# A change to a kernel

A Trainium2 kernel in raw Bass. Each change is traced through the code before it is run; then its result is given, and at the end why.

## The inputs

From the reference program:

~~~python
D_MODEL = 2048
BATCH = 1
SEQ = 256
DEPTH = 2
GRID_W = 64
CTX_LEN = 256
EPS = 1e-6
HEAD_DIM = 128
A_WIDTH = D_MODEL // 2
A_CH = 128
A_GROUPS = A_WIDTH // A_CH
CHUNK = 128
B_HEADS = (D_MODEL // 2) // HEAD_DIM
B_KV_HEADS = max(1, B_HEADS // 4)
B_GROUP = B_HEADS // B_KV_HEADS
B_Q_W = B_HEADS * HEAD_DIM
B_KV_W = B_KV_HEADS * HEAD_DIM
Q_BLOCK = 128
ROPE_THETA = 10000.0
AXIS_DIM = HEAD_DIM // 2
AB_SPLITS = (A_WIDTH, 2 * A_WIDTH, 3 * A_WIDTH, 3 * A_WIDTH + B_Q_W,
             3 * A_WIDTH + B_Q_W + B_KV_W, 3 * A_WIDTH + B_Q_W + 2 * B_KV_W)
AB_IN_W = 3 * A_WIDTH + 2 * B_Q_W + 2 * B_KV_W
AB_OUT_W = A_WIDTH + B_Q_W
DN_K_HEADS = D_MODEL // HEAD_DIM
DN_V_HEADS = 2 * DN_K_HEADS
DN_K_W = DN_K_HEADS * HEAD_DIM
DN_V_W = DN_V_HEADS * HEAD_DIM
DN_QKV_W = 2 * DN_K_W + DN_V_W
DN_IN_W = DN_QKV_W + DN_V_W + 4 * DN_V_HEADS
DN_CHUNK = 64
CONV_K = 5
kernel_name = 'hybrid_prefix_gmlp_gqa_gdn'
F32 = jnp.float32
_drawn_inputs = setup_inputs
def setup_inputs(seed: int = 0) -> dict:
    key = jax.random.key(seed)
    ks = jax.random.split(key, 20)
    n_even = (DEPTH + 1) // 2
    n_odd = DEPTH // 2
    def nrm(k, shape, scale):
        return jax.random.normal(k, shape, F32) * scale
    dt = jnp.exp(jax.random.uniform(ks[16], (n_odd, 2, DN_V_HEADS), F32,
                                    math.log(1e-3), math.log(1e-1)))
    return {
        'x': nrm(ks[0], (BATCH, SEQ, D_MODEL), 1.0),
        'c': nrm(ks[1], (BATCH, D_MODEL), 1.0),
        'ctx': nrm(ks[2], (BATCH, CTX_LEN, D_MODEL), 1.0),
        'c_ctx': nrm(ks[3], (D_MODEL,), 1.0),
        'norm_w': 1.0 + nrm(ks[4], (DEPTH, D_MODEL), 0.02),
        'ada_w': nrm(ks[5], (DEPTH, D_MODEL, 3 * D_MODEL), 0.5 * D_MODEL ** -0.5),
        'ada_b': nrm(ks[6], (DEPTH, 3 * D_MODEL), 0.02),
        'ab_w_in': nrm(ks[7], (n_even, D_MODEL, AB_IN_W), D_MODEL ** -0.5),
        'ab_w_out': nrm(ks[8], (n_even, AB_OUT_W, D_MODEL), AB_OUT_W ** -0.5),
        'sgu_w': nrm(ks[9], (n_even, A_GROUPS, CHUNK, CHUNK), CHUNK ** -0.5),
        'sgu_b': nrm(ks[10], (n_even, A_GROUPS, CHUNK), 0.02),
        'q_norm_w': 1.0 + nrm(ks[11], (n_even, HEAD_DIM), 0.02),
        'k_norm_w': 1.0 + nrm(ks[12], (n_even, HEAD_DIM), 0.02),
        'dn_w_in': nrm(ks[13], (n_odd, D_MODEL, DN_IN_W), D_MODEL ** -0.5),
        'dn_conv_w': nrm(ks[14], (n_odd, CONV_K, DN_QKV_W), CONV_K ** -0.5),
        'dn_a_log': jnp.log(jax.random.uniform(ks[15], (n_odd, 2, DN_V_HEADS), F32, 1.0, 16.0)),
        'dn_dt_bias': dt + jnp.log(-jnp.expm1(-dt)),
        'dn_norm_w': 1.0 + nrm(ks[17], (n_odd, HEAD_DIM), 0.02),
        'dn_w_out': nrm(ks[18], (n_odd, DN_V_W, D_MODEL), DN_V_W ** -0.5),
        'final_norm_w': 1.0 + nrm(ks[19], (D_MODEL,), 0.02),
    }
def setup_inputs(seed=0):
    import zlib
    import numpy as np
    out = dict(_drawn_inputs(seed))
    spreads = {}
    factors = {'norm_w': 7.126,
     'ada_b': 2.78,
     'sgu_b': 8.0,
     'q_norm_w': 8.0,
     'k_norm_w': 8.0,
     'dn_norm_w': 8.0,
     'final_norm_w': 2.912}
    for name, (base, spread) in spreads.items():
        noise = np.random.default_rng([zlib.crc32(name.encode()), seed]).standard_normal(out[name].shape)
        drawn = base * np.exp(spread * noise) if base else spread * noise
        out[name] = jnp.asarray(drawn.astype(out[name].dtype))
    for name, factor in factors.items():
        out[name] = (out[name] * factor).astype(out[name].dtype)
    return out
~~~

## The kernel

This version passes the check below. Parts that the changes do not touch are left out, as marked.

~~~python
from contextlib import ExitStack
import numpy as np
import concourse.bass as bass
from concourse import mybir
F32 = mybir.dt.float32
F32R = mybir.dt.float32r
U8 = mybir.dt.uint8
ALU = mybir.AluOpType
ACT = mybir.ActivationFunctionType
AX = mybir.AxisListType.X
P = 128
D = 2048
KT = D // P
SEG = 256
T = 2 * SEG
NT = T // P
HD = 128
HALF = 8
AW = D // 2
GROUPS = AW // P
QH = (D // 2) // HD
KVH = QH // 4
KH = D // HD
VH = 2 * KH
LEVELS = 7
B = 32
# ... lines 27 to 29 left out
SCALE = HD ** -0.5
RAW = 4
RING = 6
# ... lines 33 to 71 stand in the diff
MIXC = [("ws", GROUPS * P), ("cos", SEG), ("sin", SEG), ("rot", P)]
def offsets(table):
    out, n = {}, 0
# ... lines 75 to 78 left out
SO, NSMALL = offsets(SMALL)
MO, NMIX = offsets(MIXC)
class Chain:
    def __init__(self, eng, sem):
        self.eng, self.sem, self.n = eng, sem, 0
    def link(self, ins):
# ... lines 85 to 91 stand in the diff
            return ctx.enter_context(nc.sbuf_tensor(name, shape, dt))
        used = {}
        def sem(name):
            if name not in used:
                used[name] = ctx.enter_context(nc.semaphore(name))
            return used[name]
        hh = sb("hh", [P, KT * T], F32R)
        hl = sb("hl", [P, KT * T], F32R)
        raw = sb("raw", [P, RAW, HALF * P])
        wh = sb("wh", [P, SPLIT, HALF * P], F32R)
        wl = sb("wl", [P, SPLIT, HALF * P], F32R)
        sm = sb("sm", [P, NSMALL])
        mk = sb("mk", [P, NMASK], U8)
        ones = sb("ones", [P, P])
        mod = sb("mod", [P, 2 * 3 * KT, 2])
        affa = sb("affa", [P, KT, 2])
        eps = sb("eps", [P, 2])
        def smc(name):
            return sm[:, SO[name][0]:SO[name][1]]
        scope = ExitStack()
        count = [0]
        def cut(width, dt=F32):
            count[0] += 1
            return scope.enter_context(nc.sbuf_tensor(f"scratch{count[0]}", [P, width], dt))[:, :]
        ident = smc("ident")
        hhv = hh[:, :].rearrange("p (k t) -> p k t", t=T)
        hlv = hl[:, :].rearrange("p (k t) -> p k t", t=T)
# ... lines 119 to 129 stand in the diff
        n_sq = [cut(T), cut(T)]
        n_acc = cut(T)
        n_rinv = cut(T)
        n_full = [cut(T), cut(T)]
        n_t = [cut(T), cut(T)]
        def norm_t(layer, k):
            return xres[:, k % 8, :] if layer else n_t[k % 2]
        def norm_full(layer, k):
            return xres[:, 8 + k % 8, :] if layer else n_full[k % 2]
# ... lines 139 to 144 stand in the diff
        vva = cut(KVH * T)
        a_sq = cut(T)
# ... lines 147 to 175 left out
        PFall, VNall, SRall = [cut(NT * T) for _ in range(3)]
# ... lines 177 to 188 left out
        acc = [cut(T), cut(T)]
# ... lines 190 to 206 left out
        def col(kind, h, t, u):
            n = kind * 16 + t * 4 + u
            return ckb[h % 2][:, n:n + 1]
        def coef(kind, h, t):
            n = kind * 16 + t * 4
            return cfb[h % 2][:, n:n + 4].rearrange("p (u o) -> p u o", o=1).to_broadcast([P, 4, P])
# ... lines 213 to 218 left out
        def over4(ap):
            return ap.rearrange("p (o n) -> p o n", o=1).to_broadcast([P, 4, P])
        def each_v(ap):
            return ap.rearrange("p (d o n) -> p d o n", o=1, n=P).to_broadcast([P, 2, 2, P])
# ... lines 223 to 226 left out
        def first(dr, half):
            return 2 * half + dr
        def last(dr, half):
            return 2 * half + 1 - dr
        def halfs(n):
            return slice(2 * n * B, 2 * (n + 1) * B)
# ... lines 233 to 238 left out
        pb = [ctx.enter_context(nc.psum_tensor(f"bank{i}", [P, T], F32)) for i in range(8)]
        PA, PB = pb[0], pb[1]
        base_bank = [pb[2 + g][:, :].rearrange("p (m s n) -> p m s n", s=2, n=B) for g in range(2)]
# ... lines 242 to 259 stand in the diff
                eng.wait_ge(sem("front_done"), h - SPLIT + 1)
            eng.activation(fh[h % SPLIT], ring[ring_slot("half", h)], ACT.Copy).then_inc(sem("front_hi"), 1)
        def front_split_lo(eng, h):
            eng.wait_ge(sem("front_hi"), h + 1)
            eng.tensor_tensor(fl[h % SPLIT], ring[ring_slot("half", h)], fh[h % SPLIT].bitcast(F32), ALU.subtract)\
               .then_inc(sem("front_lo"), 1)
# ... lines 266 to 284 left out
        def wait_lo(eng, s):
            o = s - NDELTA
            if lo_by_dve(s):
                eng.wait_ge(sem("rear_lo_dve"), o // 2 + 1)
            else:
                eng.wait_ge(sem("rear_lo"), s + 1 if o < 0 else NDELTA + o // 2 + 1)
        def rear_load(eng, s, src):
            if s >= RAW:
                wait_lo(eng, s - RAW)
            eng.dma_start(raw[:, s % RAW, :], src).then_inc(sem(f"rear_in{s % RAW}"), 16)
        def rear_split_hi(eng, s):
            eng.wait_ge(sem(f"rear_in{s % RAW}"), (s // RAW + 1) * 16)
            o = s - NDELTA
            if o >= 5:
                eng.wait_ge(sem("rear_done"), s - 4)
            elif o >= SPLIT:
                eng.wait_ge(sem("ylo_ready"), KH)
            elif s >= SPLIT:
                eng.wait_ge(sem("rear_done"), s - SPLIT + 1)
            eng.activation(buffers(s)[0], raw[:, s % RAW, :], ACT.Copy).then_inc(sem("rear_hi"), 1)
        def rear_split_lo(eng, s):
            eng.wait_ge(sem("rear_hi"), s + 1)
            eng.tensor_tensor(buffers(s)[1], raw[:, s % RAW, :], buffers(s)[0].bitcast(F32), ALU.subtract)\
               .then_inc(sem("rear_lo_dve" if lo_by_dve(s) else "rear_lo"), 1)
        @block.sync
        def _(sp):
            sp.dma_start(sm[:, :], small).then_inc(sem("small_in"), 16)
            sp.dma_start(mbuf, xT).then_inc(sem("x_in"), 16)
# ... lines 313 to 320 stand in the diff
            for a in range(NEARLY):
                ada_loads(a, 0, 8)
                for h in SOONER.get(a, ()):
                    half_loads(w_in0, 0, h, h + 1)
            half_loads(w_in0, 0, 3, RING)
# ... lines 326 to 347 stand in the diff
            sp.wait_ge(sem("x1_ready"), 2 * KT)
            sp.dma_start(keep_x1, xv[:, :, SEG:T]).then_inc(sem("x1_kept"), 16)
            for s in range(2, 10):
                rear_load(sp, s, w_in1[s, :, :])
            def grow_load(h):
                if h >= 2:
                    sp.wait_ge(sem("w6_made"), h - 1)
                sp.dma_start(CTb[h % 2], keep_g[h:h + 1, :].to_broadcast([P, NT * T])).then_inc(sem(f"grow_in{h % 2}"), 16)
            def y_store(h):
                sp.wait_ge(sem("ylo_ready"), h + 1)
                sp.dma_start(keep_y[0, h, :, :], yh.bitcast(F32)).then_inc(sem("y_kept"), 16)
                sp.dma_start(keep_y[1, h, :, :], yl.bitcast(F32)).then_inc(sem("y_kept"), 16)
            sp.wait_ge(sem("gt_copied"), 1)
            for t in range(NT):
                for dr in range(2):
                    p0 = (t % 2) * 2 * VH + dr * VH
                    dst = keep_g.rearrange("i (t d v n) -> i t d v n", t=NT, d=2, v=2)[:, t, dr, :, :]
# ... lines 365 to 367 left out
            for i in range(KH):
                base = 10 + 12 * i
                if i < KH - 1:
                    rear_load(sp, base, w_in1[base, :, :])
                    rear_load(sp, base + 1, w_in1[base + 1, :, :])
                    grow_load(i + 1)
                    for s in range(base + 2, base + 8):
                        rear_load(sp, s, w_in1[s, :, :])
                    if i:
                        y_store(i - 1)
                    for s in range(base + 8, base + 12):
                        rear_load(sp, s, w_in1[s, :, :])
# ... lines 380 to 387 left out
            for h in range(KH - 1):
                back = sem("g_kept" if h < KH // 2 else "y_back")
                sp.dma_start(hh[:, h * T:(h + 1) * T].bitcast(F32), keep_y[0, h, :, :]).then_inc(back, 16)
                sp.dma_start(hl[:, h * T:(h + 1) * T].bitcast(F32), keep_y[1, h, :, :]).then_inc(back, 16)
            sp.wait_ge(sem("ylo_ready"), KH)
            sp.wait_ge(sem("x1_kept"), 16)
            sp.dma_start(x1, keep_x1).then_inc(sem("x1_back"), 16)
# ... lines 395 to 408 left out
        def _(pe):
            def ada(a, first, last, bank):
                for e in range(first, last):
                    ring_wait(pe, "mod", 8 * a + e)
                    unit = ring[ring_slot("mod", 8 * a + e)]
                    for b in range(2):
                        k = 2 * e + b
                        q = 32 * (k % 4)
                        done = pe.matmul(bank[q:q + 32, :], silc[:, 32 * k:32 * k + 32], unit[:, b * T:(b + 1) * T],
                                         start=(k < 4), stop=(k >= KT - 4))
                    done.then_inc(sem("ada_done"), 1)
            def ada_sum(a, bank):
                pe.wait_ge(sem("rows_ready"), a + 1)
                for m in range(4):
                    done = pe.matmul(bank[:, 2 * m:2 * m + 2], mrow[a % 2][:, m * P:(m + 1) * P], smc("pick"),
                                     start=True, stop=True)
                done.then_inc(sem("ada_summed"), 1)
# ... lines 426 to 428 left out
            def front_half(h, ps, first, last, ready=None, part=None):
                pe.wait_ge(sem("front_lo"), h + 1)
                w, r = fh[h % SPLIT], fl[h % SPLIT]
                for k in range(HALF):
                    kk = (h % 2 if part is None else part) * HALF + k
                    if ready:
                        pe.wait_ge(sem(ready), kk + 1)
                    pe.matmul(ps, w[:, k * P:(k + 1) * P], hhv[:, kk, :], start=first and k == 0, stop=False)
                    pe.matmul(ps, w[:, k * P:(k + 1) * P], hlv[:, kk, :], start=False, stop=False)
                    done = pe.matmul(ps, r[:, k * P:(k + 1) * P], hhv[:, kk, :], start=False,
                                     stop=last and k == HALF - 1)
                done.then_inc(sem("front_done"), 1)
            def front_tile(h, ps, ready=None):
                front_half(h, ps, True, False, ready)
                front_half(h + 1, ps, False, True, ready)
# ... lines 444 to 446 left out
            for a in range(NEARLY):
                if a >= 2:
                    pe.wait_ge(sem("mod_added"), a - 1)
# ... lines 450 to 471 left out
            def vv_turn(g):
                pe.wait_ge(sem("kv_copied"), KVH + g + 1)
# ... lines 474 to 477 left out
            front_half(2, pb[0][:, :], False, True, "h_lo", 1)
            front_half(3, pb[1][:, :], False, True, None, 1)
            pe.wait_ge(sem("mod_added"), NEARLY)
# ... lines 481 to 488 left out
            def attend(n):
                kv = n // (GROUPS // KVH)
# ... lines 491 to 493 left out
                for s in range(2):
                    pe.matmul(pb[7][:, 0:SEG], vva[:, kv * T + s * P:kv * T + (s + 1) * P],
                              a_pt[:, s * SEG:(s + 1) * SEG], start=(s == 0), stop=(s == 1))
                for s in range(NT):
                    done = pe.matmul(pb[7][:, SEG:T], vva[:, kv * T + s * P:kv * T + (s + 1) * P],
# ... lines 499 to 505 stand in the diff
                if n:
# ... lines 507 to 526 stand in the diff
                if n:
                    pe.wait_ge(sem("a_merged"), n)
                else:
                    pe.wait_ge(sem("vv_ready"), KVH)
# ... lines 531 to 540 stand in the diff
                    done = pe.matmul(dst, a_q[:, t * P:(t + 1) * P],
                                     kTa[:, kv * T:kv * T + (SEG if t < 2 else T)], start=True, stop=True)
                done.then_inc(sem("scored"), 1)
                pe.wait_ge(sem("vn_ready"), n + 1)
                for t in range(NT):
                    done = pe.matmul(pb[5][:, t * P:(t + 1) * P], a_vn[:, t * P:(t + 1) * P],
# ... lines 547 to 555 stand in the diff
                        done = pe.transpose(pb[6][:, s * SEG + t * P:s * SEG + (t + 1) * P],
                                            a_p[:, t * SEG + s * P:t * SEG + (s + 1) * P], ident)
# ... lines 558 to 565 left out
            attend(GROUPS - 1)
            for t in range(KT):
                if t >= 4:
                    pe.wait_ge(sem("x1_ready"), 2 * (t - 3))
                front_tile(HOUT + 2 * t, pb[OBANK[t % 4]][:, :], "merged_lo" if t == 0 else None)
            square_sum(1)
            def products(s, k0, k1, ps, t0, t1, first, last, ready=None):
                w, r = buffers(s)
                for k in range(k0, k1):
                    kk = (s % 2) * HALF + k
                    if ready:
                        pe.wait_ge(sem(ready), KT + kk + 1)
                    pe.matmul(ps, w[:, k * P:(k + 1) * P], hhv[:, kk, t0:t1], start=first and k == k0, stop=False)
# ... lines 579 to 581 left out
                if k1 == HALF:
# ... lines 583 to 960 left out
        def _(act):
# ... lines 962 to 984 left out
            def ada_rows(a, bank):
                act.wait_ge(sem("ada_done"), 8 * (a + 1))
                if a >= 2:
                    act.wait_ge(sem("ada_summed"), a - 1)
                act.activation(mrow[a % 2], bank[:, :], ACT.Copy).then_inc(sem("rows_ready"), 1)
            act.wait_ge(sem("small_in"), 16)
            act.wait_ge(sem("consts"), 4)
            act.activation(silc.rearrange("p (k n) -> p k n", n=32)[:, :, 0:2],
                           smc("cond").rearrange("p (k n) -> p k n", n=2), ACT.Silu).then_inc(sem("sil_ready"), 1)
# ... lines 994 to 1027 left out
            def k_root(g):
# ... lines 1029 to 1031 left out
                act.activation(a_rinv, pb[3 - g][:, :], ACT.Sqrt, scale=1.0 / HD, bias=eps[:, 0:1])\
# ... lines 1033 to 1044 left out
            front_split_hi(act, HMIX)
            front_split_hi(act, HMIX + 1)
            kv_copy(3)
            def pt_copy(n):
                for s, bank in enumerate((6, 3, 4)):
# ... lines 1050 to 1052 left out
                    act.activation(a_pt[:, s * T:(s + 1) * T], pb[bank][:, :], ACT.Copy).then_inc(sem("pt_copied"), 1)
            def gb_silu(n):
                act.wait_ge(sem("front_done"), HMIX + 10 * n + 10)
# ... lines 1056 to 1063 stand in the diff
                    pt_copy(n - 1)
                else:
                    for g in range(KVH):
# ... lines 1067 to 1074 left out
                else:
                    act.wait_ge(sem("k_summed"), KVH)
# ... lines 1077 to 1079 left out
                front_split_hi(act, h + 5)
                act.wait_ge(sem("front_done"), h + 4)
# ... lines 1082 to 1088 stand in the diff
                   .then_inc(sem("q_root"), 1)
                front_split_hi(act, h + 6)
                front_split_hi(act, h + 7)
                front_split_hi(act, h + 8)
                act.wait_ge(sem("v_var"), n + 1)
                act.activation(a_col[:, 8:12], a_col[:, 4:8], ACT.Sqrt, scale=1.0 / P, bias=eps[:, 1:2])\
                   .then_inc(sem("v_root"), 1)
                front_split_hi(act, h + 9)
                act.wait_ge(sem("front_done"), h + 8)
# ... lines 1098 to 1104 stand in the diff
                for t in range(NT):
                    src = pb[6][:, t * SEG:(t + 1) * SEG] if t < 2 else pb[1 + t][:, :]
                    dst = a_p[:, t * SEG:(t + 1) * SEG] if t < 2 else a_p[:, T + (t - 2) * T:T + (t - 1) * T]
                    act.activation(dst, src, ACT.Exp, bias=a_col[:, 20 + t:21 + t], scale=SCALE,
# ... lines 1109 to 1111 left out
            gb_silu(GROUPS - 1)
            pt_copy(GROUPS - 1)
            act.wait_ge(sem("front_done"), HOUT)
            act.wait_ge(sem("a_merged"), GROUPS)
            for k in range(KT):
                if k >= GROUPS:
                    act.wait_ge(sem("b_merged"), k - GROUPS + 1)
                act.activation(hhv[:, k, :], xv[:, k, :], ACT.Copy).then_inc(sem("merged_hi"), 1)
            for t in range(KT):
                for h in range(HOUT + 2 * t + 2, min(HOUT + 2 * t + 4, NHALF0)):
# ... lines 1122 to 1142 left out
            act.activation(b_t[3], b_t[2], ACT.Ln, bias=1.0).then_inc(sem("soft_ready"), 1)
# ... lines 1144 to 1166 left out
            def silu_k(h):
                act.wait_ge(sem("k_conv"), h + 1)
                act.activation(kT[h % 2], acc[0], ACT.Silu).then_inc(sem("k_silu"), 1)
            def silu_q(h):
                act.wait_ge(sem("q_conv"), h + 1)
                ch.link(act.activation(qT[h % 2], acc[1][:, 0:SEG], ACT.Silu))
                act.activation(acc[1][:, SEG:T], qT[h % 2], ACT.Square).then_inc(sem("dq_squared"), 1)
            def silu_v(h, v):
                act.wait_ge(sem("v_conv"), 2 * h + v + 1)
                act.activation(acc[v], acc[v], ACT.Silu).then_inc(sem("v_silu"), 1)
            def silu_z(h, bank):
# ... lines 1178 to 1180 left out
                act.activation(zs, bank[:, :], ACT.Silu).then_inc(sem("z_silu"), 1)
# ... lines 1182 to 1342 left out
        def _(dve):
# ... lines 1344 to 1347 left out
            dve.memset(silc, 0.0).then_inc(sem("consts"), 1)
            dve.wait_ge(sem("small_in"), 16)
            def ada_add(a, bank):
                tile = BLOCKS[a] * 4
                bias = sm[:, SO["ada_b"][0] + tile:SO["ada_b"][0] + tile + 4]
                dve.wait_ge(sem("ada_summed"), a + 1)
                dve.tensor_tensor(mod[:, tile:tile + 4, :], bank[:, 0:8].rearrange("p (n c) -> p n c", c=2),
                                  bias.rearrange("p (n o) -> p n o", o=1).to_broadcast([P, 4, 2]), ALU.add)\
                   .then_inc(sem("mod_added"), 1)
            def affine(layer, k0, k1, added):
                m = layer * 3 * KT + KT
                nw = sm[:, SO["norm_w"][0] + layer * KT + k0:SO["norm_w"][0] + layer * KT + k1]
                dve.wait_ge(sem("mod_added"), added)
                dve.scalar_tensor_tensor(out=affa[:, k0:k1, :], in0=mod[:, m + k0:m + k1, :], scalar=1.0,
                                         in1=nw.rearrange("p (k o) -> p k o", o=1).to_broadcast([P, k1 - k0, 2]),
                                         op0=ALU.add, op1=ALU.mult).then_inc(sem("aff_ready"), 1)
# ... lines 1364 to 1366 left out
            def norm_scale(layer, k):
# ... lines 1368 to 1371 left out
                if layer:
# ... lines 1373 to 1376 left out
                    ins = dve.tensor_scalar(norm_full(1, k)[:, SEG:T], norm_t(1, k)[:, SEG:T], affa[:, k, 1:2],
                                            mod[:, m, 1:2], ALU.mult, ALU.add)
# ... lines 1379 to 1383 left out
            ada_add(0, pb[2])
            for p in range(4):
                for a in range(max(1, 2 * p), 2 * p + 2):
                    ada_add(a, pb[2 + a % 2])
# ... lines 1388 to 1390 left out
                for k in range(4 * p, 4 * p + 4):
                    norm_scale(0, k)
# ... lines 1393 to 1398 stand in the diff
                dve.scalar_tensor_tensor(out=dst, in0=dst, scalar=w, in1=a_rinv, op0=ALU.mult, op1=ALU.mult)\
                   .then_inc(sem(done), 1)
            def rope(dst, turned, value, done):
# ... lines 1402 to 1404 left out
                dve.tensor_tensor(dst, dst, a_rot, ALU.add).then_inc(sem(done), 1)
            dve.wait_ge(sem("mix_in"), 32)
            for g in range(KVH):
                head_norm(kTa[:, g * T:(g + 1) * T], smc("k_w"), "k_root", g + 1, "k_normed")
            for g in range(KVH):
                dve.wait_ge(sem("k_normed"), g + 1)
                rope(kTa[:, g * T + SEG:(g + 1) * T], "k_rotated", g + 1, "k_ready")
            def b_merge(n):
# ... lines 1413 to 1425 stand in the diff
                if n:
                    dve.wait_ge(sem("mixed"), n)
# ... lines 1428 to 1431 left out
                mean = a_col[:, 12:16].rearrange("p (t o) -> p t o", o=1).to_broadcast([P, NT, P])
# ... lines 1433 to 1435 left out
                   .then_inc(sem("v_var"), 1)
                dve.wait_ge(sem("v_root"), n + 1)
# ... lines 1438 to 1443 stand in the diff
                dve.reduce_max(a_col[:, 28:30], pb[6][:, :].rearrange("p (t s) -> p t s", s=SEG), axis=AX)
                dve.reduce_max(a_col[:, 30:31], pb[3][:, :], axis=AX)
# ... lines 1446 to 1450 left out
                rep = sgub[:, n * P:(n + 1) * P].rearrange("p (o n) -> p o n", o=1).to_broadcast([P, NT, P])
                ch.link(dve.tensor_tensor(xv[:, n, :].rearrange("p (t n) -> p t n", n=P),
                                          pb[5][:, :].rearrange("p (t n) -> p t n", n=P), rep, ALU.add))
                dve.tensor_tensor(xv[:, n, :], xv[:, n, :], a_ug, ALU.mult).then_inc(sem("a_merged"), 1)
                dve.wait_ge(sem("exp_done"), 4 * (n + 1))
                ch.link(dve.reciprocal(a_col[:, 32:36], a_col[:, 24:28]))
# ... lines 1457 to 1463 stand in the diff
                   .then_inc(sem("merged_lo"), 1)
            dve.wait_ge(sem("front_done"), HOUT)
            for k in range(4):
                merged_lo(k)
            b_merge(GROUPS - 1)
# ... lines 1469 to 1474 stand in the diff
                    sl = slice(s * SEG, (s + 1) * SEG)
# ... lines 1476 to 1481 stand in the diff
            for k in range(KT):
                norm_scale(1, k)
# ... lines 1484 to 1486 left out
            for t in range(NT):
                for dr in range(2):
                    o = (2 * t + dr) * VH
                    dve.tensor_tensor(b_t[0][:, o:o + VH], ba[:, chunk(t, dr), dr, 1, :], dtb[:, dr, :], ALU.add)
# ... lines 1491 to 1496 left out
            ch.link(dve.tensor_tensor(b_t[3], b_t[3], b_t[0], ALU.add))
# ... lines 1498 to 1504 left out
            def flat(kind):
                return colv[:, kind * 8:kind * 8 + 8, :].rearrange("p r h -> p (r h)")
            def conv_tap(dst, src, h, n, width, j):
                o3 = dst.rearrange("p (s t) -> p s t", t=SEG)
                i3 = src.rearrange("p (s t) -> p s t", t=SEG)
                k = (2, 0, 1, 3, 4)[j]
                w0 = SO["conv_w"][0] + h * 20 + n * 5 + k
                tap = sm[:, w0:w0 + 1]
                if j == 0:
                    ch.link(dve.tensor_scalar(dst, src, tap, None, ALU.mult))
# ... lines 1515 to 1548 left out
            def coefficients(h):
# ... lines 1550 to 1552 left out
                for kind, src in enumerate((BETA, BEKD)):
# ... lines 1554 to 1556 left out
                    for b in range(2):
                        for dr in range(2):
                            by = pv[:, :, b if dr == 0 else 1 - b].rearrange("p (a o) -> p a o", o=1)\
                                .to_broadcast([P, 2, 2])
                            last = dve.tensor_tensor(dst[:, :, b, dr, :], cv[:, :, b, dr, :], by, ALU.mult)
# ... lines 1562 to 1564 left out
            SMALL = mk[:, 6 * P:].rearrange("p (l o u n) -> p l o u n", o=1, u=4, n=B)
# ... lines 1566 to 1568 left out
            def read_kk(h):
# ... lines 1570 to 1574 left out
                for b in range(2):
                    for dr in range(2):
                        m = STRICT[:, dr:dr + 1, :].to_broadcast([P, 2, P])
                        last = dve.tensor_tensor(out5[:, :, b, dr, :], in4[:, :, b if dr == 0 else 1 - b, :], m, ALU.mult)
                last.then_inc(sem("kk_read"), 1)
            def read_kq(h):
                dve.wait_ge(sem("kq_made"), h + 1)
                dve.tensor_scalar(epsq[h % 2], PA[:, SEG:SEG + NT], EPS * HD, EPS * EPS * HD, ALU.mult, ALU.add)
                for t in range(2):
                    for dr in range(2):
                        c = t if dr == 0 else 1 - t
                        last = dve.tensor_tensor(KQM[:, (2 * t + dr) * P:(2 * t + dr + 1) * P],
# ... lines 1587 to 1593 left out
            def outputs(h):
                dve.wait_ge(sem("o_copied"), h + 1)
                for tt in range(2):
                    for v in range(2):
                        o = (2 * tt + v) * P
                        last = dve.scalar_tensor_tensor(
# ... lines 1600 to 1602 left out
                for tt in range(2):
                    for v in range(2):
                        o = (2 * tt + v) * P
                        last = dve.scalar_tensor_tensor(
# ... lines 1607 to 1609 left out
            def root_argument(h):
                dve.wait_ge(sem("so_ready"), h + 1)
                dve.scalar_tensor_tensor(out=rin, in0=so, scalar=1.0 / HD, in1=epsq[h % 2], op0=ALU.mult,
                                         op1=ALU.add).then_inc(sem("rin_ready"), 1)
            def gate(h):
# ... lines 1615 to 1617 left out
                for n in range(4):
                    ns = slice(n * P, (n + 1) * P)
                    last = dve.scalar_tensor_tensor(out=yb[:, ns], in0=ob[:, ns], scalar=o_rstd[:, n:n + 1],
# ... lines 1621 to 1669 left out
            def scan_r(i, t):
                dve.wait_ge(sem("ks_made"), 3 * i + t)
                for u in range(4):
                    c = chunk(t, u // 2)
                    last = dve.scalar_tensor_tensor(
# ... lines 1675 to 1683 left out
            def scan_s(i, t):
# ... lines 1685 to 1689 left out
                for u in range(4):
                    us = slice(u * P, (u + 1) * P)
                    last = dve.scalar_tensor_tensor(out=SR[t][:, us], in0=SR[t - 1][:, us], scalar=col(GL, i, t, u),
# ... lines 1693 to 1784 left out
            for t in range(KT):
# ... lines 1786 to 1788 left out
                dve.scalar_tensor_tensor(out=x1[:, t, :], in0=(pb[2 + t % 2] if t else PA)[:, 0:SEG],
                                         scalar=mod[:, 5 * KT + t, 1:2], in1=x1[:, t, :],
                                         op0=ALU.mult, op1=ALU.add).then_inc(sem("x2_ready"), 1)
# ... lines 1792 to 1799 left out
        def _(pool):
            def add_squares(layer, k):
# ... lines 1802 to 1805 left out
                pool.tensor_tensor(n_acc, n_acc, n_sq[k % 2], ALU.add).then_inc(sem("n_added"), 1)
# ... lines 1807 to 1881 left out
            def add_final(k):
# ... lines 1883 to 1885 left out
                pool.tensor_tensor(f_acc, f_acc, f_sq[k % 2], ALU.add).then_inc(sem("n_added"), 1)
# ... lines 1887 to 1896 left out
def halves(w):
    rows, cols = w.shape
    parts = rows // (HALF * P)
# ... lines 1900 to 1907 stand in the diff
def tokens_last(a):
    return a.T.reshape(KT, P, -1).transpose(1, 0, 2).reshape(P, -1)
def columns(v):
    return np.asarray(v).reshape(-1, P).T
def constants():
    r = np.arange(P)
    ident = np.eye(P, dtype=np.float32)
    tri = np.concatenate([r[:, None] <= r[None, :], r[:, None] >= r[None, :]], 1).astype(np.float32)
# ... lines 1916 to 1918 left out
    def turned(l):
        return np.tile(np.concatenate([l[:B, :B], l[:B, :B], l[:B, :B].T, l[:B, :B].T], 1), (P // B, 1))
    masks = np.concatenate([m for l in lo[5:] for m in (l, l.T)] + [strict.T, strict] + [turned(l) for l in lo[:5]], 1).astype(np.uint8)
    level0 = turned(lo[0].T).astype(np.float32)
    axis = HD // 2
    row = np.repeat(np.arange(SEG // 64), 64).astype(np.float32)
    colm = np.tile(np.arange(64), SEG // 64).astype(np.float32)
    freqs = (np.float32(10000.0) ** (-np.arange(0, axis, 2, dtype=np.float32) / np.float32(axis))).astype(np.float32)
    ang = np.concatenate([row[:, None] * freqs, row[:, None] * freqs, colm[:, None] * freqs, colm[:, None] * freqs], 1)
    rot = np.zeros((P, P), np.float32)
# ... lines 1929 to 1932 left out
    return ident, tri, masks, level0, np.cos(ang).T.astype(np.float32), np.sin(ang).T.astype(np.float32), rot
def kernel(x, c, ctx, c_ctx, norm_w, ada_w, ada_b, ab_w_in, ab_w_out, sgu_w, sgu_b, q_norm_w, k_norm_w,
# ... lines 1935 to 1937 left out
    c_all = lambda *a: np.ascontiguousarray(np.concatenate(a, 1))
    ident, tri, masks, level0, cos, sin, rot = constants()
    xT = tokens_last(np.concatenate([ctx[0], x[0]], 0))
    cond = np.stack([columns(c_ctx), columns(c[0])], 2).reshape(P, 2 * KT)
    def spread(a):
        return np.broadcast_to(np.asarray(a).reshape(1, -1), (P, np.asarray(a).size))
    conv = np.asarray(dn_conv_w[0]).T.reshape(-1, P, 5)
    order = [t for h in range(KH) for t in (KH + h, h, 2 * KH + 2 * h, 2 * KH + 2 * h + 1)]
    conv = conv[order].transpose(1, 0, 2).reshape(P, -1)
    pick = (np.arange(P)[:, None] % 32 == np.arange(2)[None, :]).astype(np.float32)
    small = c_all(cond, columns(ada_b.reshape(-1)), columns(norm_w.reshape(-1)), columns(final_norm_w),
                  columns(q_norm_w[0]), columns(k_norm_w[0]), columns(dn_norm_w[0]), conv,
                  spread(dn_dt_bias[0]), spread(dn_a_log[0]), ident, tri, pick, level0)
    mixc = c_all(np.asarray(sgu_w[0]).transpose(2, 0, 1).reshape(P, -1), cos, sin, rot)
    h0 = halves(np.asarray(ab_w_in[0]))
    tiles0 = [32, 33, 34, 35] + [t for g in range(GROUPS) for t in (24 + g, 8 + g, g, 16 + g, 36 + g)]
    order0 = [2 * t + b for t in tiles0 for b in range(2)]
    order0[1:3] = order0[2:0:-1]
    h0 = h0[order0]
    w1 = np.asarray(dn_w_in[0])
    h1 = halves(w1[:, np.r_[0:8 * D // 2, 6 * D:6 * D + P]]).reshape(-1, 2, P, HALF * P)
    z1 = quarters(w1[:, 4 * D:6 * D])
    kqv = [h1[[h if h else KH, KH + h if h else 0, 2 * KH + 2 * h, 2 * KH + 2 * h + 1]].reshape(8, P, HALF * P) for h in range(KH)]
    stream = [h1[4 * KH], kqv[0]]
# ... lines 1962 to 1969 stand in the diff
    arrays = {k: np.ascontiguousarray(v) for k, v in arrays.items()}
    nc = bacc.Bacc("TRN2", target_bir_lowering=False, num_devices=1)
    args = {k: nc.dram_tensor(k, v.shape, mybir.dt.from_np(v.dtype), kind="ExternalInput").ap()
            for k, v in arrays.items()}
    y = nc.dram_tensor("y", (KT, P, SEG), F32, kind="ExternalOutput").ap()
    keep = nc.dram_tensor("keep_x1", (P, KT, SEG), F32).ap()
    keep_g = nc.dram_tensor("keep_g", (KH, NT * T), F32).ap()
    keep_y = nc.dram_tensor("keep_y", (2, KH, P, T), F32).ap()
    build(nc, out=y, keep_x1=keep, keep_g=keep_g, keep_y=keep_y, **args)
    r = run_bass_kernel_spmd(nc, [arrays], core_ids=[0])
    return r.results[0]["y"].reshape(D, SEG).T.reshape(1, SEG, D)
~~~

## The check

Each version is built for the chip and then run in the instruction-level simulator with its race detector on. The run must end, and the outputs must be finite and agree with the reference within bounds. A version can fail by a data race, a semaphore race, a deadlock, NaN or inf, wrong values, a read of memory that it has not written, or a refusal by the build. The simulator fills memory that was never written with NaN and refuses most reads of bytes that still belong to an earlier tile. The race detector takes semaphore waits and drains, with what follows from them, as order. Queue order serves between TensorE's matmuls and transposes, except in the row-tile case below; on another engine it does not order a compute instruction's write after an earlier compute instruction's read, whatever the distance. It also counts as data races, when nothing orders them, two engines on one PSUM bank and 32-partition quadrant, reads included; two matmuls from different row tiles of one tiling mode into one bank and quadrant; and two Pool instructions in which different Q7 cores both read or both write the same 16 partitions, the cores being counted from each operand's start partition. A wait on an engine's compute instruction covers its earlier compute instructions. Most reads of SBUF or PSUM bytes last written under another tensor's name are refused, padding included.

## Change 1, to the kernel above

~~~diff
--- before.py
+++ after.py
@@ -33,39 +33,35 @@
 SPLIT = 3
 MODBLK = 12
 EARLY = [0, 4, 1, 5, 2, 6, 3, 7]
-LATE = [8, 9, 10, 11] + list(range(MODBLK, 2 * MODBLK))
-BLOCKS = EARLY + LATE
+BLOCKS = EARLY
 SOONER = {5: (0, 1), 6: (2,)}
+LATE = list(range(2 * KT, 6 * KT))
+UNITS = [(tile, b) for b in range(2) for tile in LATE]
+NLATE = len(LATE)
+GAPS = [(4, 1, 3, 3)] * 5 + [(4, 1, 3, 1), (4, 1, 3, 3), (4, 1, 3, 0)]
+PERTILE = 3
 NHALF0 = 4 * KVH + 10 * GROUPS + 2 * KT
 def front_places():
-    place, n = {}, 0
-    def half(h):
-        nonlocal n
-        place["half", h] = n
-        n += 1
-    def eighths(a, first, last):
-        nonlocal n
-        for e in range(first, last):
-            place["mod", 8 * a + e] = n
-            n += 1
+    order = []
     for a in range(len(EARLY)):
-        eighths(a, 0, 8)
-        for h in SOONER.get(a, ()):
-            half(h)
-    for h in range(3, 4 * KVH):
-        half(h)
-    for g in range(GROUPS):
-        h0, a = 4 * KVH + 10 * g, len(EARLY) + 2 * g
-        for t in range(5):
-            half(h0 + 2 * t)
-            half(h0 + 2 * t + 1)
-            if t < 4:
-                eighths(a + t // 2, 4 * (t % 2), 4 * (t % 2) + 4)
-    for h in range(4 * KVH + 10 * GROUPS, NHALF0):
-        half(h)
-    return place
-PLACE = front_places()
-AT = {n: what for what, n in PLACE.items()}
+        order += [("mod", 8 * a + e) for e in range(8)]
+        order += [("half", h) for h in SOONER.get(a, ())]
+    slots = {what: n % RING for n, what in enumerate(order)}
+    for h in range(3, NHALF0):
+        order.append(("half", h))
+        slots["half", h] = h % RAW
+    for u in range(len(UNITS)):
+        order.append(("unit", u))
+        slots["unit", u] = RAW + u % (RING - RAW)
+    previous, nth, last, count = {}, {}, {}, {}
+    for what in order:
+        slot = slots[what]
+        previous[what] = last.get(slot)
+        count[slot] = count.get(slot, 0) + 1
+        nth[what] = count[slot]
+        last[slot] = what
+    return slots, previous, nth
+SLOT, PREVIOUS, NTH = front_places()
 SMALL = [("cond", 2 * KT), ("ada_b", 2 * 3 * KT), ("norm_w", 2 * KT), ("final_w", KT), ("q_w", 1), ("k_w", 1),
          ("o_w", 1), ("conv_w", KH * 4 * 5), ("dt_bias", 2 * VH), ("a_log", 2 * VH), ("ident", P), ("tri", 2 * P),
          ("pick", 2), ("level0", P)]
@@ -85,7 +81,7 @@
         ins.then_inc(self.sem, 1)
         self.n += 1
         self.eng.wait_ge(self.sem, self.n)
-def build(nc, xT, w_ada, w_in0, w_out0, w_in1, w_out1, small, mixc, sgu_b, masks, out, keep_x1, keep_g, keep_y):
+def build(nc, xT, w_ada, w_late, cond_row, w_in0, w_out0, w_in1, w_out1, small, mixc, sgu_b, masks, out, keep_x1, keep_g, keep_y):
     ctx = ExitStack()
     with ctx:
         def sb(name, shape, dt=F32):
@@ -119,11 +115,12 @@
         hhy = hh[:, :].rearrange("p (k t) -> p k t", t=SEG)
         hly = hl[:, :].rearrange("p (k t) -> p k t", t=SEG)
         def front_room():
-            return [cut(HALF * P) for _ in range(RING - RAW)], cut(KT * 32), [cut(T), cut(T)]
+            return [cut(HALF * P) for _ in range(RING - RAW)]
         mbuf = cut(KT * T)
         xv = mbuf.rearrange("p (k t) -> p k t", t=T)
-        more_raw, silc, mrow = front_room()
+        more_raw = front_room()
         ring = [raw[:, s, :] for s in range(RAW)] + more_raw
+        silc, mrow = cut(KT * 32), [cut(T), cut(T)]
         fh = [wh[:, s, :] for s in range(SPLIT)]
         fl = [wl[:, s, :] for s in range(SPLIT)]
         xres = cut(KT * T).rearrange("p (k t) -> p k t", t=T)
@@ -139,6 +136,7 @@
         scope.close()
         cut(KT * T)
         front_room()
+        crow = cut(2 * HALF * P).rearrange("p (c k) -> p c k", c=2)
         mc = cut(NMIX)
         sgub = cut(GROUPS * P)
         kTa = cut(KVH * T)
@@ -242,18 +240,18 @@
         block = ctx.enter_context(nc.Block())
         HMIX, HOUT = 4 * KVH, 4 * KVH + 10 * GROUPS
         NEARLY = len(EARLY)
+        NMIXED = sum(map(sum, GAPS))
         OBANK = [0, 1, 3, 4]
         def ring_slot(kind, i):
-            return PLACE[kind, i] % RING
+            return SLOT[kind, i]
         def ring_load(eng, kind, i, src):
-            n = PLACE[kind, i]
-            if n >= RING:
-                was, w = AT[n - RING]
-                eng.wait_ge(sem("ada_done") if was == "mod" else sem("front_lo"), w + 1)
-            eng.dma_start(ring[n % RING], src).then_inc(sem(f"ring_in{n % RING}"), 16)
+            if PREVIOUS[kind, i]:
+                was, w = PREVIOUS[kind, i]
+                eng.wait_ge(sem({"mod": "ada_done", "half": "front_lo", "unit": "late_done"}[was]), w + 1)
+            slot = SLOT[kind, i]
+            eng.dma_start(ring[slot], src).then_inc(sem(f"ring_in{slot}"), 16)
         def ring_wait(eng, kind, i):
-            n = PLACE[kind, i]
-            eng.wait_ge(sem(f"ring_in{n % RING}"), (n // RING + 1) * 16)
+            eng.wait_ge(sem(f"ring_in{SLOT[kind, i]}"), NTH[kind, i] * 16)
         def front_split_hi(eng, h):
             ring_wait(eng, "half", h)
             if h >= SPLIT:
@@ -313,8 +311,7 @@
             sp.dma_start(mk[:, :], masks).then_inc(sem("masks_in"), 16)
             def ada_loads(a, first, last):
                 for e in range(first, last):
-                    ring_load(sp, "mod", 8 * a + e, w_ada[BLOCKS[a] // MODBLK,
-                                                          BLOCKS[a] % MODBLK, e, :, :])
+                    ring_load(sp, "mod", 8 * a + e, w_ada[BLOCKS[a], e, :, :])
             def half_loads(w, h0, first, last):
                 for h in range(first, last):
                     ring_load(sp, "half", h, w[h - h0, :, :])
@@ -326,22 +323,39 @@
             sp.wait_ge(sem("h_lo"), KT)
             sp.dma_start(mc, mixc).then_inc(sem("mix_in"), 16)
             sp.dma_start(sgub, sgu_b[0:1, :].to_broadcast([P, GROUPS * P])).then_inc(sem("mix_in"), 16)
+            sp.dma_start(crow, cond_row[0:1, :, 0:HALF * P].to_broadcast([P, 2, HALF * P])).then_inc(sem("crow_in"), 16)
+            def unit_loads(first, last):
+                for u in range(first, last):
+                    tile, b = UNITS[u]
+                    ring_load(sp, "unit", u, w_late[tile - LATE[0], b, :, :])
             half_loads(w_in0, 0, RING, HMIX)
+            unit_loads(0, 2)
+            u = 2
             for n in range(GROUPS):
-                h, a = HMIX + 10 * n, NEARLY + 2 * n
-                half_loads(w_in0, 0, h, h + 2)
-                ada_loads(a, 0, 4)
-                half_loads(w_in0, 0, h + 2, h + 4)
-                ada_loads(a, 4, 8)
-                half_loads(w_in0, 0, h + 4, h + 6)
-                ada_loads(a + 1, 0, 4)
-                half_loads(w_in0, 0, h + 6, h + 8)
-                ada_loads(a + 1, 4, 8)
-                half_loads(w_in0, 0, h + 8, h + 10)
+                h = HMIX + 10 * n
+                for j in range(10):
+                    half_loads(w_in0, 0, h + j, h + j + 1)
+                    if n == 6 and j == 6:
+                        sp.wait_ge(sem("late_done"), NLATE)
+                        sp.dma_start(crow, cond_row[0:1, :, HALF * P:].to_broadcast([P, 2, HALF * P]))\
+                          .then_inc(sem("crow_in"), 16)
+                    steps = {1: 1, 3: 1, 6: 4, 7: 1, 8: 2, 9: 2} if n == 6 else {1: 1, 3: 3, 6: 2, 7: 1, 8: 2, 9: 2}
+                    some = 0 if n == 0 and j < 6 else steps.get(j, 0)
+                    some = min(some, NMIXED - u)
+                    unit_loads(u, u + some)
+                    u += some
+            unit_loads(u, NMIXED)
             half_loads(w_out0, HOUT, HOUT, HOUT + 4)
+            unit_loads(NMIXED, NMIXED + 2)
             sp.wait_ge(sem("merged_lo"), KT)
             sp.dma_start(xres, xT.rearrange("p (k t) -> p k t", t=T)).then_inc(sem("xres_in"), 16)
-            half_loads(w_out0, HOUT, HOUT + 4, NHALF0)
+            u = NMIXED + 2
+            for t in range(2, KT):
+                half_loads(w_out0, HOUT, HOUT + 2 * t, HOUT + 2 * t + 2)
+                some = min(PERTILE, len(UNITS) - u)
+                unit_loads(u, u + some)
+                u += some
+            unit_loads(u, len(UNITS))
             sp.wait_ge(sem("front_lo"), NHALF0)
             for s in range(2):
                 rear_load(sp, s, w_in1[s, :, :])
@@ -499,7 +513,7 @@
                                      a_pt[:, (2 + s) * SEG:(3 + s) * SEG], start=(s == 0), stop=(s == NT - 1))
                 done.then_inc(sem("attended"), 1)
             for n in range(GROUPS):
-                h, a, kv = HMIX + 10 * n, NEARLY + 2 * n, n // (GROUPS // KVH)
+                h, kv = HMIX + 10 * n, n // (GROUPS // KVH)
                 if n:
                     pe.wait_ge(sem("ug_ready"), n)
                 front_tile(h, pb[0][:, :])
@@ -507,20 +521,15 @@
                     attend(n - 1)
                 else:
                     vv_turn(1)
-                pe.wait_ge(sem("mod_added"), a)
                 if n == 0:
                     pe.wait_ge(sem("k_root"), KVH)
-                ada(a, 0, 4, pb[2])
-                if n:
+                else:
                     pe.wait_ge(sem("gb_read"), n)
                 front_tile(h + 2, pb[1][:, :])
-                ada(a, 4, 8, pb[2])
                 pe.wait_ge(sem("q_squared"), n + 1)
                 pe.matmul(pb[3][:, :], ones[:, :], a_sq, start=True, stop=True).then_inc(sem("q_summed"), 1)
                 pe.wait_ge(sem("q_copied"), n + 1)
-                front_half(h + 4, pb[0][:, :], True, False)
-                ada_sum(a, pb[2])
-                front_half(h + 5, pb[0][:, :], False, True)
+                front_tile(h + 4, pb[0][:, :])
                 pe.wait_ge(sem("q_normed"), n + 1)
                 pe.matmul(pb[4][:, 0:SEG], ROT, a_q[:, SEG:T], start=True, stop=True).then_inc(sem("q_rotated"), 1)
                 pe.wait_ge(sem("v_copied"), n + 1)
@@ -531,10 +540,7 @@
                 for t in range(NT):
                     done = pe.transpose(pb[5][:, t * P:(t + 1) * P], a_vT[:, t * P:(t + 1) * P], ident)
                 done.then_inc(sem("v_turned"), 1)
-                pe.wait_ge(sem("mod_added"), a + 1)
-                ada(a + 1, 0, 4, pb[2])
                 front_tile(h + 6, pb[1][:, :])
-                ada(a + 1, 4, 8, pb[2])
                 pe.wait_ge(sem("q_ready"), n + 1)
                 for t in range(NT):
                     dst = pb[6][:, t * SEG:(t + 1) * SEG] if t < 2 else pb[1 + t][:, :]
@@ -547,9 +553,7 @@
                                      mc[:, n * P:(n + 1) * P], start=True, stop=True)
                 done.then_inc(sem("mixed"), 1)
                 pe.wait_ge(sem("ga_read"), n + 1)
-                front_half(h + 8, pb[1][:, :], True, False)
-                ada_sum(a + 1, pb[2])
-                front_half(h + 9, pb[1][:, :], False, True)
+                front_tile(h + 8, pb[1][:, :])
                 pe.wait_ge(sem("p_ready"), 4 * (n + 1))
                 for t in range(2):
                     for s in range(2):
@@ -1056,8 +1060,12 @@
                 if n:
                     act.wait_ge(sem("b_merged"), n)
                 act.activation(a_gb, pb[1][:, :], ACT.Silu).then_inc(sem("gb_read"), 1)
+            def cond_silu(b):
+                act.wait_ge(sem("crow_in"), 16 * (b + 1))
+                act.activation(crow, crow, ACT.Silu).then_inc(sem("crow_ready"), 1)
+            cond_silu(0)
             for n in range(GROUPS):
-                h, a = HMIX + 10 * n, NEARLY + 2 * n
+                h = HMIX + 10 * n
                 front_split_hi(act, h + 2)
                 if n:
                     gb_silu(n - 1)
@@ -1082,7 +1090,8 @@
                 if n:
                     act.wait_ge(sem("v_turned"), n)
                 act.activation(a_vT, pb[1][:, :], ACT.Copy).then_inc(sem("v_copied"), 1)
-                ada_rows(a, pb[2])
+                if n == 6:
+                    cond_silu(1)
                 act.wait_ge(sem("q_summed"), n + 1)
                 act.wait_ge(sem("q_normed" if n else "k_normed"), n if n else KVH)
                 act.activation(a_rinv, pb[3][:, :], ACT.Sqrt, scale=1.0 / HD, bias=eps[:, 0:1])\
@@ -1098,7 +1107,6 @@
                 if n:
                     act.wait_ge(sem("ug_ready"), n)
                 act.activation(a_ga, pb[1][:, :], ACT.Silu).then_inc(sem("ga_read"), 1)
-                ada_rows(a + 1, pb[2])
                 act.wait_ge(sem("max_ready"), n + 1)
                 if n:
                     act.wait_ge(sem("p_turned"), 3 * n)
@@ -1393,6 +1401,28 @@
                     if k > 4 * p:
                         norm_lo(k - 1)
                 norm_lo(4 * p + 3)
+            def late(u):
+                tile, b = UNITS[u]
+                ring_wait(dve, "unit", u)
+                dve.wait_ge(sem("crow_ready"), b + 1)
+                if b:
+                    dve.wait_ge(sem("late_done"), u - NLATE + 1)
+                unit = ring[ring_slot("unit", u)]
+                both = tile < 5 * KT
+                bias = sm[:, SO["ada_b"][0] + tile:SO["ada_b"][0] + tile + 1]
+                for j in range(2):
+                    js = slice(j * T, (j + 1) * T)
+                    if j:
+                        dve.wait_ge(sem("late_half"), u + 1)
+                    elif u:
+                        dve.wait_ge(sem("late_done"), u)
+                    for c in range(0 if both else 1, 2):
+                        acc = mod[:, tile, c:c + 1]
+                        done = dve.tensor_tensor_reduce(unit[:, js] if c else pb[2][:, :], unit[:, js], crow[:, c, js], 1.0,
+                                                        acc if b or j else bias, ALU.mult, ALU.add, acc)
+                    if j == 0:
+                        done.then_inc(sem("late_half"), 1)
+                done.then_inc(sem("late_done"), 1)
             def head_norm(dst, w, rooted, value, done):
                 dve.wait_ge(sem(rooted), value)
                 ch.link(dve.reciprocal(a_rinv, a_rinv))
@@ -1413,13 +1443,17 @@
                 dve.wait_ge(sem("gb_read"), n + 1)
                 dve.wait_ge(sem("attended"), n + 1)
                 dve.tensor_tensor(xv[:, GROUPS + n, :], pb[7][:, :], a_gb, ALU.mult).then_inc(sem("b_merged"), 1)
+            unit = iter(range(len(UNITS)))
+            def lates(n):
+                for _ in range(n):
+                    late(next(unit))
             for n in range(GROUPS):
-                a = NEARLY + 2 * n
                 if n:
                     b_merge(n - 1)
+                lates(GAPS[n][0])
                 dve.wait_ge(sem("q_copied"), n + 1)
                 head_norm(a_q, smc("q_w"), "q_root", n + 1, "q_normed")
-                ada_add(a, pb[2])
+                lates(GAPS[n][1])
                 dve.wait_ge(sem("q_normed"), n + 1)
                 rope(a_q[:, SEG:T], "q_rotated", n + 1, "q_ready")
                 dve.wait_ge(sem("v_turned"), n + 1)
@@ -1438,6 +1472,7 @@
                 ch.link(dve.reciprocal(a_col[:, 16:20], a_col[:, 8:12]))
                 rstd = a_col[:, 16:20].rearrange("p (t o) -> p t o", o=1).to_broadcast([P, NT, P])
                 dve.tensor_tensor(vn3, vn3, rstd, ALU.mult).then_inc(sem("vn_ready"), 1)
+                lates(GAPS[n][2])
                 dve.wait_ge(sem("ga_read"), n + 1)
                 dve.tensor_tensor(a_ug, pb[0][:, :], a_ga, ALU.mult).then_inc(sem("ug_ready"), 1)
                 dve.wait_ge(sem("scored"), n + 1)
@@ -1457,7 +1492,7 @@
                 for t in range(NT):
                     pr = a_p[:, t * SEG:(t + 1) * SEG] if t < 2 else a_p[:, T + (t - 2) * T:T + (t - 1) * T]
                     dve.tensor_scalar(pr, pr, a_col[:, 32 + t:33 + t], None, ALU.mult).then_inc(sem("p_ready"), 1)
-                ada_add(a + 1, pb[2])
+                lates(GAPS[n][3])
             def merged_lo(k):
                 dve.wait_ge(sem("merged_hi"), k + 1)
                 dve.tensor_tensor(hlv[:, k, :], xv[:, k, :], hhv[:, k, :].bitcast(F32), ALU.subtract)\
@@ -1469,6 +1504,7 @@
             for k in range(4, KT):
                 merged_lo(k)
             dve.wait_ge(sem("xres_in"), 16)
+            dve.wait_ge(sem("late_done"), NLATE + KT)
             for t in range(KT):
                 dve.wait_ge(sem("front_done"), HOUT + 2 * t + 2)
                 for s in range(2):
@@ -1476,6 +1512,8 @@
                     dve.scalar_tensor_tensor(out=xv[:, t, sl], in0=pb[OBANK[t % 4]][:, sl],
                                              scalar=mod[:, 2 * KT + t, s:s + 1], in1=xres[:, t, sl],
                                              op0=ALU.mult, op1=ALU.add).then_inc(sem("x1_ready"), 1)
+                lates(min(PERTILE, len(UNITS) - NMIXED - PERTILE * t))
+            dve.wait_ge(sem("late_done"), len(UNITS))
             affine(1, 0, KT, len(BLOCKS))
             dve.wait_ge(sem("x1_ready"), 2 * KT)
             norm_inverse(1)
@@ -1900,8 +1938,8 @@
     t = w.reshape(parts, HALF, P, cols // P, P).transpose(3, 0, 2, 1, 4)
     return t.reshape(cols // P * parts, P, HALF * P)
 def eighths(w):
-    t = w.reshape(KT // 2, 2, P, MODBLK, T).transpose(3, 0, 2, 1, 4)
-    return t.reshape(MODBLK, KT // 2, P, 2 * T)
+    t = w.reshape(KT // 2, 2, P, -1, T).transpose(3, 0, 2, 1, 4)
+    return t.reshape(-1, KT // 2, P, 2 * T)
 def quarters(w):
     t = w.reshape(4, 4, P, -1, SEG).transpose(3, 0, 2, 1, 4)
     return t.reshape(-1, 4, P, 4 * SEG)
@@ -1962,8 +2000,11 @@
     for h in range(KH):
         stream += kqv[h + 1:h + 2] + [z1[h]]
     h1 = np.concatenate(stream, 0)
+    late = np.concatenate([np.asarray(ada_w[0])[:, 2 * D:], np.asarray(ada_w[1])], 1).T
+    late = late.reshape(NLATE, P, 2, HALF * P).transpose(0, 2, 1, 3)
     arrays = {
-        "xT": xT, "w_ada": np.stack([eighths(np.asarray(ada_w[l])) for l in range(2)]), "w_in0": h0,
+        "xT": xT, "w_ada": eighths(np.asarray(ada_w[0])[:, :2 * D]), "w_late": late, "w_in0": h0,
+        "cond_row": np.stack([np.asarray(c_ctx), np.asarray(c[0])]).reshape(1, 2, D),
         "w_out0": halves(np.asarray(ab_w_out[0])), "w_in1": h1, "w_out1": halves(np.asarray(dn_w_out[0])),
         "small": small, "mixc": mixc, "sgu_b": np.asarray(sgu_b[0]).reshape(1, -1), "masks": masks,
     }
~~~

### Trace

1. The diff, hunk by hunk.
- Tables: `BLOCKS = EARLY`; new `UNITS`, `GAPS`, `PERTILE`. Halves from 3 on use slots h % 4, and late units use slots 4 and 5.
- `build` signature: `w_late`, `cond_row`. `front_room` keeps only the two extra ring slots, while `silc` and `mrow` are cut separately in the first scope. `crow` is cut in the second.
- `ring_load` and `ring_wait` go by `PREVIOUS`, `NTH` and `SLOT`, with `late_done` new.
- SP: `crow` loaded twice (`crow_in`), unit loads interleaved.
- PE: `ada` and `ada_sum` leave the mixing loop, and bank 2 with them.
- ACT: `cond_silu` (`crow_ready`) replaces `ada_rows`.
- DVE: `late(u)` on `mod`, `pb[2]` and the unit slots, with `late_half` and `late_done`; `lates` in four gaps and in the output loop.
- Host: `w_late`, `cond_row`, a reshaped `w_ada`.

2. Counts. `LATE` is tiles 32 to 95, so `NLATE` = 64 and there are 128 units. `GAPS` sums to 55 + 9 + 11 + 8 = 83. The output loop takes min(3, 45 − 3t): three for t = 0 to 14, zero at t = 15, which gives 45. 83 + 45 = 128, so the iterator ends exactly.

3. Ring. The early order has 64 eighths and 3 halves, places 0 to 66. Half 3 follows place 63 (eighth 60), half 4 place 66, unit 0 place 64, unit 1 place 65. Each load waits for the consumer of the previous occupant: `ada_done`, `front_lo` or `late_done` at w + 1. PE, ACT and DVE wait for `NTH * 16` on the slot's semaphore, Pool for `front_hi`. One load per slot is in flight, so no semaphore is met by mixed increments.

4. Values. `w_late` is (64, 2, 128, 1024), with output column on the partition and the input index on the free axis. Unit (tile, 0) starts from `bias`, j = 1 goes on from `acc`, and unit (tile, 1) does too. `mod[:, tile, 0]` is skipped from tile 80 on; `x2_ready` reads `mod[:, 5 * KT + t, 1:2]` only, and `affine(1)` reads tiles 64 to 79. The arithmetic agrees.

5. Can SP lock up at n = 6? Loads before it: 2 in advance, 7 in n = 0, 11 in each of n = 1 to 5, so u = 64. Steps 1 and 3 load units 64 and 65, which need `late_done` 63 and 64, and DVE has done 64 units by the end of n = 5. Then `late_done >= 64` passes and `crow` is reloaded. Unit 64 on DVE waits for `crow_ready` 2. ACT reaches `cond_silu(1)` after `front_done >= h + 4`, which needs halves up to h + 3, and after splitting h + 5, loaded at j = 5. Units 66 to 69 need `late_done` 65 to 68, met by the first four units of that gap. The printed lines show no cycle.

6. Bank 2. `k_root` for g = 1 reads `pb[2]` on ACT, and DVE's k `head_norm` waits for `k_root` 2 before any `late`. The printed mixing stages use banks 0, 1, 3, 4, 5, 6 and 7; `OBANK` has 0, 1, 3, 4. The bank of `vv_turn` is in left-out lines, so nothing is concluded on it. Each 512-wide fp32 output fills exactly one bank, and fp32 is a legal VectorE write to PSUM.

7. Inside `late`, who orders successive DVE accesses? Between j = 0 and j = 1 stands `dve.wait_ge(sem("late_half"), u + 1)`, so `acc` and the rewrite of `pb[2]` are ordered. Between units stands `dve.wait_ge(sem("late_done"), u)`. The remaining pair is c = 0 and c = 1 at one j.

8. Take unit 0: tile 32, b = 0, `both` true, slot 4, j = 0. c = 0 runs with `out = pb[2][:, :]`, `in0 = unit[:, 0:512]`, `in1 = crow[:, 0, 0:512]`. c = 1 runs with `out = unit[:, 0:512]` and the same `in0`. So the second instruction writes the 2 KiB per partition that the first one reads. Between them there is no wait; the increment is attached only after the c loop, to the c = 1 instruction. Could VectorE's queue serve as order? The check's rule says that, off TensorE, queue order does not order a write after an earlier read, whatever the distance. The Trainium skill's VectorE page likewise describes a next instruction that is not held starting earlier, and says its pipeline drain is no data-visibility fence. No semaphore closes this pair. It recurs at j = 1 and in every unit with tile below 80.

9. Is the in-place c = 1 operand itself a fault? Input and output coincide exactly in one instruction, not partially, and `acc` is a scalar read before the accumulator write. That is harmless; the separate reader c = 0 is the trouble.

10. `crow`'s place. If the second scope starts again at the first scope's base, in words: `mbuf` 8192, `more_raw` 2048, then `silc` 512 and `mrow` 1024, so `xres` starts at 11776. In the second scope `crow` covers 10240 to 12288. That overlaps the first 512 words of `xres`, which are `crow[:, 1, 512:1024]`. For the first load, `silc` and `mrow` are dead: `h_lo` KT follows all eight `mod_added`, hence the `ada_sum` reads.

11. The other end of that overlap: SP waits for `merged_lo` KT, then loads `xres`, while units 83 to 127 still read `crow[:, 1, 512:1024]`. DVE passes `dve.wait_ge(sem("xres_in"), 16)` before `late(83)`, so the write and these reads are ordered, but the bytes belong to `xres`. On that layout the read is refused as another tensor's data. It comes much later than step 8.

12. Space: `crow` adds 8 KiB and 6 KiB leaves the second scope, a growth of 2 KiB; the total cannot be formed from the printed lines.

13. Ranking. The unordered read-then-write of the ring slot is on every schedule, already at unit 0 in group 0. The `crow`/`xres` overlap is met only in the output projection and rests on the allocator reusing the base. The forecast is a data race between the two DVE reductions on `unit[:, js]`.

Verdict before the run: it fails with a data race (chance of passing: 6 in 100).

### Result

The version read memory that it had not written, or went out of bounds.

~~~text
RuntimeError: Attempt to read data for sbuf tensor scratch19 (id: 35) accessed memory that's potentially conflicting with
  - scratch7 (line 111, 
~~~

## Trying a fix

Steps 10 and 11 found it: `scratch19` is `crow`, `scratch7` is `xres`. With the scopes sharing a base, `crow` ends at word 12288 and `xres` starts at 11776, so 512 live words must separate. Dead `n_t[0]` can fill them. Step 8's pair also needs its wait.

~~~diff
--- before.py
+++ after.py
@@ -124,4 +124,5 @@
         fh = [wh[:, s, :] for s in range(SPLIT)]
         fl = [wl[:, s, :] for s in range(SPLIT)]
+        n_t = [cut(T)]
         xres = cut(KT * T).rearrange("p (k t) -> p k t", t=T)
         n_sq = [cut(T), cut(T)]
@@ -129,5 +130,5 @@
         n_rinv = cut(T)
         n_full = [cut(T), cut(T)]
-        n_t = [cut(T), cut(T)]
+        n_t.append(cut(T))
         def norm_t(layer, k):
             return xres[:, k % 8, :] if layer else n_t[k % 2]
@@ -1421,4 +1422,6 @@
                         done = dve.tensor_tensor_reduce(unit[:, js] if c else pb[2][:, :], unit[:, js], crow[:, c, js], 1.0,
                                                         acc if b or j else bias, ALU.mult, ALU.add, acc)
+                        if c == 0:
+                            ch.link(done)
                     if j == 0:
                         done.then_inc(sem("late_half"), 1)
~~~

`n_t[0]` takes words 11776 to 12288 and `xres` starts where `crow` ends, with the scope total unchanged. `n_t` serves only layer 0 and is dead at `h_lo` KT. The link orders c = 0 before the write of c = 1 and adds no cycle. The risk is the shift by 512 words of `xres`, `n_sq`, `n_acc` and `n_rinv` against later scratch tensors whose waits stand in left-out lines. A pass is likelier than not. Chance of passing: 77 in 100.

The patched version passed the check.

The run confirms the new layout: `crow` now meets `n_t[0]` instead of `xres`, which cures the fault and keeps the whole change. That `n_t[0]` is dead by then rests partly on left-out lines. The move shifts `n_full` by 512 words too, which the list of shifted tensors above omits; only `n_t[1]` keeps its place. "Step 8's pair also needs its wait" is not proven: the failing run did not report that pair. The patched version was not run on a chip.

## Why change 1 failed

The rule that decides is the check's: most reads of SBUF or PSUM bytes last written under another tensor's name are refused, and DVE's read of `crow` is one of them. Before the change both `front_room` calls included `silc` and `mrow`, so these buffers ended where `xres` began in both scopes, and nothing read during the output projection lay over it.

A chip would be harmed too (not run): the code orders the overwrite before the reads, so `mod` would be summed from x data.

The trace in hindsight. Steps 10 and 11 reached the real cause with the right words. Step 13 went wrong in placing it second because it "rests on the allocator reusing the base". The printed sizes settle that: the five large fixed buffers take 104 KiB and the first scope 94 KiB, so the second scope's 32 KiB `cut(KT * T)` alone would pass 224 KiB without reuse. The unused `cut(KT * T)` and `front_room()` after `scope.close()` are also pure placeholders.

Steps 8 and 13 took the c = 0 read and the c = 1 write of `unit[:, js]` for a race on every schedule. The failing run reported the read of `crow`, not that pair, although the pair comes as early as unit 0. The patched version orders the pair and moves `xres` together, so its pass does not show that the pair needed a wait. Whether the unlinked pair is safe on a chip was not run. The certainty of step 13 rested on step 8's reading of the queue-order rule and of the VectorE page, and neither run bears it out.

To carry over. When a change removes buffers from a placeholder shared by two overlaid scopes, add up both scopes in words and check each later-scope tensor against first-scope tensors that are written again while it is still being read. Use the total space to decide whether bases must be reused before calling the overlap conditional.
